# Two-layer modulated trunk with gMLP, sparse attention and squared-ReLU feed-forward

A Trainium2 kernel in Tile, and a series of changes to it. Each change is traced through the code, then its result is given.

The kernel sends 256 tokens, as two chunks of 128 rows, through a gMLP block, a feed-forward block, an attention block and a second feed-forward block. `drive` writes both chunks as generators, chunk 1 following chunk 0 at a distance set by `LAG`, so that each weight split into `hi` and `lo` by chunk 0 is used again by chunk 1 and then released. Between chunk 0's steps `bg_step` advances the `ada_vec` generators, which build the modulation columns and gate rows either in a `psY` tile on the tensor engine or in the single `accp` tile on the vector engine. Matmuls accumulate in `psY` and `psA`, transposes go through the two slots of `psT`, and the scalar and vector engines carry results back to SBUF. The framework derives all waits from the tiles' accesses and grants the slots of a tag in the order in which the code first writes its tiles.

## The inputs

The reference program's inputs, by name, type and shape:

~~~text
x: float32 [1, 256, 1024]
c: float32 [1, 1024]
ada_w: float32 [2, 1024, 6144]
ada_b: float32 [2, 6144]
norm_g: float32 [2, 4, 1024]
a_w_in: float32 [1, 1024, 2048]
a_ln_g: float32 [1, 1024]
a_ln_b: float32 [1, 1024]
a_w_s: float32 [1, 8, 128, 128]
a_b_s: float32 [1, 8, 128]
a_w_out: float32 [1, 1024, 1024]
kv_ada_w: float32 [1024, 2048]
kv_ada_b: float32 [2048]
kv_norm_g: float32 [1024]
kv_w: float32 [1024, 1536]
cmp_pos: float32 [2, 32, 64]
cmp_w1: float32 [2, 2048, 256]
cmp_b1: float32 [2, 256]
cmp_w2: float32 [2, 256, 64]
cmp_b2: float32 [2, 64]
b_w_in: float32 [1, 1024, 1072]
b_w_out: float32 [1, 1024, 1024]
ff_w_in: float32 [2, 1024, 4096]
ff_w_out: float32 [2, 4096, 1024]
~~~

## The kernel

This version passes the check below.

~~~python
from contextlib import ExitStack
import concourse.bass as bass
import concourse.tile as tile
from concourse import mybir
from concourse.masks import make_identity
from concourse._compat import with_exitstack
F32 = mybir.dt.float32
F32R = mybir.dt.float32r
AF = mybir.ActivationFunctionType
ALU = mybir.AluOpType
AX = mybir.AxisListType
PSUM = bass.MemoryType.PSUM
P = 128
D = 1024
KB = D // P
T = 256
FF = 4096
EPS = 1e-6
NEG = -1e30
RING = 7
LAG = 5
RATES = (1.5, 0.75, 0.9, 0.3)
@with_exitstack
def trunk(ctx: ExitStack, tc: tile.TileContext, x, c, ada_w, ada_b, norm_g, a_w_in, a_ln_g, a_ln_b,
          a_w_s, a_b_s, a_w_out, kv_ada_w, kv_ada_b, kv_norm_g, kv_w, cmp_pos, cmp_w1, cmp_b1,
          cmp_w2, cmp_b2, b_w_in, b_w_out, ff_w_in, ff_w_out, out):
    nc = tc.nc
    cp = ctx.enter_context(tc.tile_pool(name="cp", bufs=1))
    rawp = ctx.enter_context(tc.tile_pool(name="rawp", bufs=6))
    wp = ctx.enter_context(tc.tile_pool(name="wp", bufs=RING))
    hp = ctx.enter_context(tc.tile_pool(name="hp", bufs=2))
    accp = ctx.enter_context(tc.tile_pool(name="accp", bufs=1))
    tp = ctx.enter_context(tc.tile_pool(name="tp", bufs=4))
    rp = ctx.enter_context(tc.tile_pool(name="rp", bufs=3))
    gp = ctx.enter_context(tc.tile_pool(name="gp", bufs=2))
    sp = ctx.enter_context(tc.tile_pool(name="sp", bufs=14))
    psY = ctx.enter_context(tc.tile_pool(name="psY", bufs=4, space=PSUM))
    psA = ctx.enter_context(tc.tile_pool(name="psA", bufs=2, space=PSUM))
    psT = ctx.enter_context(tc.tile_pool(name="psT", bufs=2, space=PSUM))
    def tmp(name, dt=F32, shape=(P, D)):
        return tp.tile(list(shape), dt, tag="tmp", name=name)
    def pt_tile(name, dt=F32):
        return psT.tile([P, 512], dt, tag="t", name=name)
    def y_tile(name):
        return psY.tile([P, 512], F32, tag="y", name=name)
    def half(hf):
        return slice(hf * 512, hf * 512 + 512)
    def blocks(ap):
        return ap.rearrange("p (k q) -> p k q", q=P)
    xs = [cp.tile([P, D], F32, tag=f"x{ck}", name=f"x{ck}") for ck in range(2)]
    rows = tmp("rows", shape=(P, 2, P))
    nc.scalar.dma_start(rows[112:120, 0, :], c.rearrange("b (k p) -> (b k) p", p=P))
    nc.scalar.dma_start(rows[0:64, 0, :], norm_g.rearrange("l j (k p) -> (l j k) p", p=P))
    nc.scalar.dma_start(rows[64:72, 0, :], kv_norm_g.rearrange("(k p) -> k p", p=P))
    nc.scalar.dma_start(rows[72:80, 0, :], a_b_s.rearrange("l g t -> (l g) t"))
    nc.scalar.dma_start(rows[80:112, 0, :], cmp_pos.rearrange("j (o q) d -> (j o) (q d)", q=2))
    nc.scalar.dma_start(rows[0:96, 1, :], ada_b.rearrange("l (k p) -> (l k) p", p=P))
    nc.scalar.dma_start(rows[96:112, 1, :], kv_ada_b.rearrange("(k p) -> k p", p=P))
    ident = cp.tile([P, P], F32, tag="ident", name="ident")
    make_identity(nc, ident)
    identr = cp.tile([P, P], F32R, tag="identr", name="identr")
    nc.vector.tensor_copy(identr, ident)
    ones = cp.tile([P, P], F32, tag="ones", name="ones")
    nc.gpsimd.memset(ones, 1.0)
    mhalf = cp.tile([P, 1], F32, tag="mhalf", name="mhalf")
    nc.gpsimd.memset(mhalf, -0.5)
    sel = cp.tile([P, 2, P], F32, tag="sel", name="sel")
    nc.gpsimd.memset(sel, 0.0)
    for q in range(4):
        nc.gpsimd.memset(sel[32 * q:32 * q + 1, q % 2, :], 1.0)
    maskn = cp.tile([P, 2, P], F32R, tag="maskn", name="maskn")
    mk = tmp("mk", shape=(P, 2, P))
    nc.gpsimd.memset(mk, 0.0)
    nc.gpsimd.affine_select(out=mk, in_=mk, compare_op=ALU.is_ge, fill=NEG, base=0,
                            pattern=[[0, 2], [-1, P]], channel_multiplier=1)
    nc.vector.tensor_copy(maskn, mk)
    cval = cp.tile([P, 2, 16], F32, tag="cval", name="cval")
    cneg = cp.tile([P, 2, 16], F32, tag="cneg", name="cneg")
    nc.gpsimd.memset(cval, 1.0)
    nc.gpsimd.memset(cneg, 0.0)
    for t_, fill in ((cval, 0.0), (cneg, NEG)):
        nc.gpsimd.affine_select(out=t_, in_=t_, compare_op=ALU.is_ge, fill=fill, base=-31,
                                pattern=[[P, 2], [-16, 16]], channel_multiplier=1)
    pt = pt_tile("pt_rows")
    nc.tensor.transpose(pt[:, 0:120], rows[:120, 0, :], ident[:120, :120])
    nc.tensor.transpose(pt[:, 128:240], rows[:112, 1, :], ident[:112, :112])
    cols = cp.tile([P, 120], F32, tag="cols", name="cols")
    nc.vector.tensor_copy(cols, pt[:, 0:120])
    bcols = cp.tile([P, 112], F32, tag="bcols", name="bcols")
    nc.vector.tensor_copy(bcols, pt[:, 128:240])
    def ngcol(i):
        return cols[:, i * 8:(i + 1) * 8]
    bscol = cols[:, 72:80]
    poscol = cols[:, 80:112]
    cact = cp.tile([P, KB], F32, tag="cact", name="cact")
    nc.scalar.activation(cact, cols[:, 112:120], AF.Exp, scale=-1.0)
    nc.vector.tensor_scalar(cact, cact, 1.0, None, ALU.add)
    nc.vector.reciprocal(cact, cact)
    nc.vector.tensor_tensor(cact, cact, cols[:, 112:120], ALU.mult)
    cact32 = cp.tile([P, KB, 32], F32, tag="cact32", name="cact32")
    nc.vector.tensor_copy(cact32, cact[:, :, None].to_broadcast([P, KB, 32]))
    modcol = {}
    modrow = {}
    def ada_vec(key, w_ap, b_ap, bcol, kind, ng, on_pe):
        def raw_tile(kb):
            raw = rawp.tile([P, D], F32, tag="raw", name=f"aw_{key}_{kb}")
            nc.sync.dma_start(raw, w_ap[kb * P:(kb + 1) * P, :])
            return raw
        if on_pe:
            pv = y_tile(f"pv_{key}")
            if kind == "row":
                br = tmp(f"br_{key}")
                nc.sync.dma_start(br[0:1, :], b_ap)
                for hf in range(2):
                    nc.tensor.matmul(pv[32 * hf:32 * hf + 32, :], ones[0:1, 0:32], br[0:1, half(hf)],
                                     start=True, stop=False)
            for kb in range(KB):
                raw = raw_tile(kb)
                for hf in range(2):
                    q = 32 * (2 * (kb % 2) + hf)
                    nc.tensor.matmul(pv[q:q + 32, :], cact32[:, kb, :], raw[:, half(hf)],
                                     start=(kb == 1 or (kb == 0 and kind != "row")), stop=(kb >= KB - 2))
                yield
            rb = rp.tile([P, 512], F32, tag="r", name=f"rb_{key}")
            nc.scalar.activation(rb, pv, AF.Copy)
        else:
            acc = accp.tile([P, D], F32, tag="acc", name=f"acc_{key}")
            if kind == "row":
                nc.gpsimd.memset(acc, 0.0)
                nc.sync.dma_start(acc[0:1, :], b_ap)
            for kb in range(KB):
                raw = raw_tile(kb)
                cs = cact[:, kb:kb + 1]
                if kb == 0 and kind != "row":
                    nc.vector.tensor_scalar(acc, raw, cs, None, ALU.mult)
                else:
                    nc.vector.scalar_tensor_tensor(acc, raw, cs, acc, ALU.mult, ALU.add)
                yield
        if kind == "row":
            def finish():
                ngb = tmp(f"ngb_{key}")
                nc.sync.dma_start(ngb, ng.partition_broadcast(P))
                g = gp.tile([P, D], F32, tag="g", name=f"g_{key}")
                for hf in range(2):
                    pg = pt_tile(f"pg_{key}_{hf}")
                    if on_pe:
                        nc.tensor.matmul(pg, sel[:, hf, :], rb, start=True, stop=True)
                    else:
                        nc.tensor.matmul(pg, ones, acc[:, half(hf)], start=True, stop=True)
                    nc.vector.tensor_tensor(g[:, half(hf)], pg, ngb[:, half(hf)], ALU.mult)
                return g
            modrow[key] = finish()
        else:
            col = cp.tile([P, KB], F32, tag=f"col_{key}", name=f"col_{key}")
            if on_pe:
                pc = pt_tile(f"pc_{key}")
                for j in range(4):
                    nc.tensor.transpose(pc[:, j * P:(j + 1) * P], rb[:, j * P:(j + 1) * P], ident)
                nc.vector.tensor_reduce(col.rearrange("p (h j) -> p h j", h=2),
                                        pc.rearrange("p (j a h r) -> p h j a r", j=4, a=2, h=2)[:, :, :, :, 0],
                                        AX.X, ALU.add)
            else:
                for hf in range(2):
                    pc = pt_tile(f"pc_{key}_{hf}")
                    for j in range(4):
                        kb = hf * 4 + j
                        nc.tensor.transpose(pc[:, j * P:(j + 1) * P], acc[:, kb * P:(kb + 1) * P], ident)
                    nc.vector.tensor_reduce(col[:, hf * 4:hf * 4 + 4], blocks(pc), AX.X, ALU.add)
            nc.vector.tensor_tensor(col, col, bcols[:, bcol:bcol + 8], ALU.add)
            if ng is not None:
                nc.vector.scalar_tensor_tensor(col, col, 1.0, ng, ALU.add, ALU.mult)
            modcol[key] = col
        yield
    def ada_layer(l, idx, name, kind, ng, on_pe):
        return ada_vec(f"{name}{l}", ada_w[l, :, idx * D:(idx + 1) * D], ada_b[l:l + 1, idx * D:(idx + 1) * D],
                       l * 48 + idx * 8, kind, ng, on_pe)
    bg = [
        ada_layer(0, 0, "sh1", "col", None, True),
        ada_layer(0, 1, "sc1", "col", ngcol(0), True),
        ada_layer(0, 2, "g1", "row", norm_g[0, 1, :], True),
        ada_layer(0, 3, "sh2", "col", None, True),
        ada_layer(0, 4, "sc2", "col", ngcol(2), True),
        ada_layer(0, 5, "g2", "row", norm_g[0, 3, :], False),
        ada_vec("kvsh", kv_ada_w[:, 0:D], None, 96, "col", None, False),
        ada_vec("kvsc", kv_ada_w[:, D:2 * D], None, 104, "col", ngcol(8), False),
        ada_layer(1, 0, "sh1", "col", None, False),
        ada_layer(1, 1, "sc1", "col", ngcol(4), False),
        ada_layer(1, 2, "g1", "row", norm_g[1, 1, :], True),
        ada_layer(1, 3, "sh2", "col", None, True),
        ada_layer(1, 4, "sc2", "col", ngcol(6), True),
        ada_layer(1, 5, "g2", "row", norm_g[1, 3, :], False),
    ]
    starts = [0] * 5 + [1] * 5 + [2] * 3 + [3]
    phase = [0]
    def bg_step():
        while bg and starts[-len(bg)] <= phase[0]:
            try:
                next(bg[0])
                return
            except StopIteration:
                bg.pop(0)
    def need(*keys):
        while any(k not in modcol and k not in modrow for k in keys):
            bg_step()
    def gate_row(key):
        need(key)
        return modrow[key]
    wcache = {}
    def weight(key, dst_src):
        if key in wcache:
            return wcache.pop(key)
        raw = rawp.tile([P, D], F32, tag="raw", name=f"w_{key}")
        n = dst_src(raw)
        hi = wp.tile([P, D], F32R, tag="hi", name=f"wh_{key}")
        lo = wp.tile([P, D], F32R, tag="lo", name=f"wl_{key}")
        nc.scalar.activation(hi[:, :n], raw[:, :n], AF.Copy)
        nc.vector.tensor_tensor(lo[:, :n], raw[:, :n], hi[:, :n].bitcast(F32), ALU.subtract)
        wcache[key] = (hi, lo)
        return hi, lo
    def w512(key, w_ap, s, n0):
        def load(raw):
            nc.sync.dma_start(raw.rearrange("p (k n) -> p k n", k=2),
                              w_ap[s * 2 * P:(s + 1) * 2 * P, n0:n0 + 512].rearrange("(k p) n -> p k n", p=P))
            return D
        return weight(key, load)
    def w1024(key, w_ap, kb):
        def load(raw):
            nc.sync.dma_start(raw, w_ap[kb * P:(kb + 1) * P, :])
            return D
        return weight(key, load)
    def mm3(ps, hh, hl, wh, wl, start, stop):
        nc.tensor.matmul(ps, hh, wh, start=start, stop=False)
        nc.tensor.matmul(ps, hh, wl, start=False, stop=False)
        nc.tensor.matmul(ps, hl, wh, start=False, stop=stop)
    def split_out(hi, lo, src):
        nc.scalar.activation(hi, src, AF.Copy)
        nc.vector.tensor_tensor(lo, src, hi.bitcast(F32), ALU.subtract)
    def small(name, n=1):
        return sp.tile([P, 16], F32, tag="small", name=name)[:, :n]
    def rms_rstd(srcs, name):
        v = small(f"ms_{name}", 2)
        for hf in range(2):
            junk = rp.tile([P, 512], F32, tag="r", name=f"junk_{name}_{hf}")
            nc.scalar.activation(junk, srcs[hf], AF.Square, scale=1.0 / 32.0, accum_out=v[:, hf:hf + 1])
        rs = small(f"rs_{name}")
        nc.gpsimd.tensor_scalar(rs, v[:, 0:1], v[:, 1:2], EPS, ALU.add, ALU.add)
        nc.gpsimd.tensor_tensor(rs, rs, mhalf, ALU.pow)
        return rs
    def hpair(name):
        return (hp.tile([P, KB, P], F32R, tag="hh", name=f"hh_{name}"),
                hp.tile([P, KB, P], F32R, tag="hl", name=f"hl_{name}"))
    def modulated(name, parts, sh, sc):
        need(sh, sc)
        hh, hl = hpair(name)
        h = tmp(f"h_{name}")
        for hf in range(2):
            for j in range(4):
                kb = hf * 4 + j
                nc.vector.tensor_scalar(h[:, kb * P:(kb + 1) * P], parts[hf][:, j * P:(j + 1) * P],
                                        modcol[sc][:, kb:kb + 1], modcol[sh][:, kb:kb + 1], ALU.mult, ALU.add)
            split_out(hh[:, hf * 4:hf * 4 + 4, :], hl[:, hf * 4:hf * 4 + 4, :], blocks(h[:, half(hf)]))
        return hh, hl
    def normed(ck, name):
        x_ = xs[ck]
        rs = rms_rstd([x_[:, half(0)], x_[:, half(1)]], f"x{name}")
        xh = tmp(f"xh_{name}")
        parts = []
        for hf in range(2):
            nc.vector.tensor_scalar(xh[:, half(hf)], x_[:, half(hf)], rs, None, ALU.mult)
            pt = pt_tile(f"ptx_{name}_{hf}")
            for j in range(4):
                kb = hf * 4 + j
                nc.tensor.transpose(pt[:, j * P:(j + 1) * P], xh[:, kb * P:(kb + 1) * P], ident)
            parts.append(pt)
        return parts
    def residual(ck, y, gkey, name):
        g = gate_row(gkey)
        t = tmp(f"res_{name}")
        for hf in range(2):
            nc.vector.tensor_tensor(t[:, half(hf)], y[hf], g[:, half(hf)], ALU.mult)
        rs = rms_rstd(y, f"y{name}")
        for hf in range(2):
            q = half(hf)
            nc.vector.scalar_tensor_tensor(xs[ck][:, q], t[:, q], rs, xs[ck][:, q], ALU.mult, ALU.add)
    def proj512(ck, name, w_ap, n0, pair):
        hh, hl = pair
        pa = psA.tile([P, 512], F32, tag="a", name=f"pa_{name}_{n0}_{ck}")
        for s in range(4):
            wh, wl = w512(f"{name}_{n0}_{s}", w_ap, s, n0)
            for j in range(2):
                kb = 2 * s + j
                q = slice(j * 512, j * 512 + 512)
                mm3(pa, hh[:, kb, :], hl[:, kb, :], wh[:, q], wl[:, q], kb == 0, kb == KB - 1)
            yield pa
    def acc1024(y, hh, hl, wh, wl, start, stop):
        for hf in range(2):
            q = slice(hf * 512, hf * 512 + 512)
            mm3(y[hf], hh, hl, wh[:, q], wl[:, q], start, stop)
    def transpose_split(src, hh, hl, name):
        pt = pt_tile(f"pts_{name}")
        for j in range(4):
            nc.tensor.transpose(pt[:, j * P:(j + 1) * P], src[:, j * P:(j + 1) * P], ident)
        split_out(hh, hl, pt.rearrange("p (k q) -> p k q", q=P))
    def feed_forward(ck, l):
        nm = f"ff{l}_{ck}"
        pair = modulated(nm, normed(ck, nm), f"sh2{l}", f"sc2{l}")
        y = [y_tile(f"y_{nm}_{hf}") for hf in range(2)]
        parts = {}
        def stage_in(fb):
            pa = None
            for pa in proj512(ck, f"fi{l}", ff_w_in[l], fb * 512, pair):
                yield
            r = rp.tile([P, 512], F32, tag="r", name=f"r_{nm}_{fb}")
            nc.scalar.activation(r, pa, AF.Relu)
            nc.vector.tensor_tensor(r, pa, r, ALU.mult)
            hh = rp.tile([P, 4, P], F32R, tag="rh", name=f"rh_{nm}_{fb}", bufs=4)
            hl = rp.tile([P, 4, P], F32R, tag="rl", name=f"rl_{nm}_{fb}", bufs=4)
            transpose_split(r, hh, hl, f"{nm}_{fb}")
            parts[fb] = (hh, hl)
        yield from stage_in(0)
        for fb in range(8):
            if fb < 7:
                yield from stage_in(fb + 1)
            hh, hl = parts.pop(fb)
            for j in range(4):
                kb = fb * 4 + j
                wh, wl = w1024(f"fo{l}_{kb}", ff_w_out[l], kb)
                acc1024(y, hh[:, j, :], hl[:, j, :], wh, wl, kb == 0, kb == 31)
                yield
        residual(ck, y, f"g2{l}", nm)
    sgu = {}
    def sgu_setup(pool):
        lng = pool.tile([P, D], F32, tag="lng", name="lng", bufs=1)
        lnb = pool.tile([P, D], F32, tag="lnb", name="lnb", bufs=1)
        ws = tmp("ws", shape=(P, 8, P))
        nc.sync.dma_start(ws, a_w_s[0].rearrange("g t s -> t g s"))
        nc.sync.dma_start(lng, a_ln_g[0, :].partition_broadcast(P))
        nc.sync.dma_start(lnb, a_ln_b[0, :].partition_broadcast(P))
        nc.gpsimd.affine_select(out=ws, in_=ws, compare_op=ALU.is_ge, fill=0.0, base=0,
                                pattern=[[0, 8], [-1, P]], channel_multiplier=1)
        wsT = pool.tile([P, 8, P], F32, tag="wsT", name="wsT", bufs=1)
        for hf in range(2):
            pt = pt_tile(f"ptws_{hf}")
            for j in range(4):
                nc.tensor.transpose(pt[:, j * P:(j + 1) * P], ws[:, hf * 4 + j, :], ident)
            nc.vector.tensor_copy(wsT[:, hf * 4:hf * 4 + 4, :], pt.rearrange("p (k q) -> p k q", q=P))
        sgu.update(lng=lng, lnb=lnb, wsT=wsT)
    def gmlp(ck, pool):
        nm = f"mix0_{ck}"
        pair = modulated(nm, normed(ck, nm), "sh10", "sc10")
        v = pool.tile([P, D], F32, tag="v", name=f"v_{ck}")
        u = pool.tile([P, D], F32, tag="u", name=f"u_{ck}")
        mix = None
        for b in (2, 3, 0, 1):
            pa = None
            for pa in proj512(ck, "ain", a_w_in[0], b * 512, pair):
                yield
            dst = v if b >= 2 else u
            q = slice((b % 2) * 512, (b % 2) * 512 + 512)
            nc.scalar.activation(dst[:, q], pa, AF.Gelu_apprx_tanh)
            if b == 3:
                st = small(f"st_{ck}", 12)
                for hf in range(2):
                    nc.vector.bn_stats(st[:, hf * 6:hf * 6 + 6], v[:, hf * 512:hf * 512 + 512])
                mv = small(f"mv_{ck}", 2)
                nc.vector.bn_aggr(mv, st)
                rs = small(f"rs_ln_{ck}")
                nc.gpsimd.tensor_scalar(rs, mv[:, 1:2], EPS, None, ALU.add)
                nc.gpsimd.tensor_tensor(rs, rs, mhalf, ALU.pow)
                nc.vector.tensor_scalar(v, v, mv[:, 0:1], rs, ALU.subtract, ALU.mult)
                nc.vector.tensor_tensor(v, v, sgu["lng"], ALU.mult)
                nc.vector.tensor_tensor(v, v, sgu["lnb"], ALU.add)
                mix = [y_tile(f"mix_{ck}_{hf}") for hf in range(2)]
                for g in range(8):
                    nc.tensor.matmul(mix[g // 4][:, (g % 4) * P:(g % 4 + 1) * P], sgu["wsT"][:, g, :],
                                     v[:, g * P:(g + 1) * P], start=True, stop=True)
        for g in range(8):
            q = slice(g * P, (g + 1) * P)
            nc.vector.scalar_tensor_tensor(u[:, q], mix[g // 4][:, (g % 4) * P:(g % 4 + 1) * P], bscol[:, g:g + 1], u[:, q], ALU.add, ALU.mult)
        hh, hl = hpair(f"ao_{ck}")
        for hf in range(2):
            transpose_split(u[:, hf * 512:hf * 512 + 512], hh[:, hf * 4:hf * 4 + 4, :],
                            hl[:, hf * 4:hf * 4 + 4, :], f"ao_{ck}_{hf}")
        sgu[f"h{ck}"] = (hh, hl)
    def gmlp_out(ck):
        hh, hl = sgu[f"h{ck}"]
        y = [y_tile(f"y_mix0_{ck}_{hf}") for hf in range(2)]
        for kb in range(KB):
            wh, wl = w1024(f"aout_{kb}", a_w_out[0], kb)
            acc1024(y, hh[:, kb, :], hl[:, kb, :], wh, wl, kb == 0, kb == KB - 1)
            yield
        residual(ck, y, "g10", f"mix0_{ck}")
    at = {}
    def nsa_setup(pool):
        at["kT"] = pool.tile([P, 4, 2, 2, T], F32R, tag="kT", name="kT", bufs=1)
        at["V"] = pool.tile([P, 2, 2, 256], F32, tag="V", name="V", bufs=1)
        at["kT2"] = pool.tile([P, 2, 4, P], F32, tag="kT2", name="kT2", bufs=1)
        at["kcH"] = pool.tile([P, 4, 16], F32R, tag="kcH", name="kcH", bufs=1)
        at["kcL"] = pool.tile([P, 4, 16], F32R, tag="kcL", name="kcL", bufs=1)
        at["gate"] = [pool.tile([P, 16, 3], F32, tag=f"gate{i}", name=f"gate{i}", bufs=1) for i in range(2)]
    def keys_values(ck, pair, pool):
        kT, V, kT2 = at["kT"], at["V"], at["kT2"]
        tok = slice(ck * P, (ck + 1) * P)
        for blk in (0, 1, 2):
            pa = None
            for pa in proj512(ck, "kv", kv_w, blk * 512, pair):
                yield
            if blk:
                br = blk - 1
                ke = tmp(f"ke_{ck}_{br}", F32R, (P, 2, 4, 2, 64))
                kp = pa[:, 0:256].rearrange("p (g d) -> p g d", d=64)
                for dup in range(2):
                    nc.scalar.activation(ke[:, 0, :, dup, :], kp, AF.Copy)
                for dup in range(2):
                    nc.vector.tensor_tensor(ke[:, 1, :, dup, :], kp, ke[:, 0, :, dup, :].bitcast(F32), ALU.subtract)
                nc.scalar.activation(V[:, ck, br, :], pa[:, 256:512], AF.Copy)
                for hl in range(2):
                    pt = pt_tile(f"ptk_{ck}_{br}_{hl}", F32R)
                    for g in range(4):
                        nc.tensor.transpose(pt[:, g * P:(g + 1) * P],
                                            ke[:, hl, g, :, :].rearrange("p a d -> p (a d)"), identr)
                    nc.vector.tensor_copy(kT[:, :, hl, br, tok], pt.rearrange("p (g q) -> p g q", q=P))
            else:
                kd = tmp(f"kd_{ck}", F32, (P, 8, 2, 64))
                kp = pa.rearrange("p (g d) -> p g d", d=64)
                nc.scalar.activation(kd[:, :, 0, :], kp, AF.Copy)
                nc.vector.tensor_copy(kd[:, :, 1, :], kp)
                for j in range(2):
                    pt = pt_tile(f"ptc_{ck}_{j}")
                    for g in range(4):
                        nc.tensor.transpose(pt[:, g * P:(g + 1) * P],
                                            kd[:, j * 4 + g, :, :].rearrange("p a d -> p (a d)"), ident)
                    pv = pt.rearrange("p (g q two) -> p g q two", g=4, two=2)
                    nc.scalar.activation(kT2[0:64, j, :, ck * 64:ck * 64 + 64], pv[0:64, :, :, 0], AF.Copy)
                    nc.vector.tensor_copy(kT2[64:128, j, :, ck * 64:ck * 64 + 64], pv[64:128, :, :, 1])
                if ck == 1:
                    compress(pool)
    def compress(pool):
        kT2 = at["kT2"]
        w2r = pool.tile([P, 2, 2, 64], F32, tag="w2r", name="w2r", bufs=1)
        nc.scalar.dma_start(w2r, cmp_w2.rearrange("j (k p) d -> p j k d", p=P))
        w2k = pool.tile([P, 2, 2, 64], F32, tag="w2k", name="w2k", bufs=1)
        for dup in range(2):
            nc.gpsimd.tensor_copy(w2k[:, :, dup, :], w2r[:, 0, :, :])
        b1 = rp.tile([1, 2, 256], F32, tag="r", name="b1")
        nc.scalar.dma_start(b1, cmp_b1[None, :, :])
        b2c = pool.tile([P, 1], F32, tag="b2c", name="b2c", bufs=1)
        for dup in range(2):
            nc.scalar.dma_start(b2c[dup * 64:dup * 64 + 64, :], cmp_b2[0, :].rearrange("(d o) -> d o", o=1))
        b2r = pool.tile([P, 64], F32, tag="b2r", name="b2r", bufs=1)
        nc.scalar.dma_start(b2r, cmp_b2[1, :].partition_broadcast(P))
        ph = psA.tile([P, 512], F32, tag="a", name="ph")
        for oh in range(2):
            blk = []
            for j in range(2):
                bt = rp.tile([P, 8, 4, 15], F32, tag="rl", name=f"blk_{j}_{oh}", bufs=4)
                for i in range(8):
                    o = oh * 8 + i
                    nc.vector.tensor_scalar(bt[:, i, :, :], kT2[:, j, :, o:o + 113:8],
                                            poscol[:, j * 16 + o:j * 16 + o + 1], None, ALU.add)
                blk.append(bt)
            for q in range(2):
                for j in range(2):
                    raw = rawp.tile([P, 4, 256], F32, tag="raw", name=f"w1_{j}_{oh}_{q}")
                    k0 = (oh * 2 + q) * 512
                    nc.sync.dma_start(raw, cmp_w1[j, k0:k0 + 512, :].rearrange("(o p) n -> p o n", p=P))
                    for i in range(4):
                        nc.tensor.matmul(ph[64 * j:64 * j + 60, 0:256],
                                         blk[j][:, q * 4 + i, :, :].rearrange("p g c -> p (g c)"), raw[:, i, :],
                                         start=(oh == 0 and q == 0 and i == 0), stop=False)
        for j in range(2):
            nc.tensor.matmul(ph[64 * j:64 * j + 60, 0:256], ones[0:1, 0:60], b1[:, j, :], start=False, stop=True)
        hid = rp.tile([P, 256], F32, tag="r", name="hid")
        for j in range(2):
            nc.scalar.activation(hid[64 * j:64 * j + 60, :], ph[64 * j:64 * j + 60, 0:256], AF.Gelu_apprx_tanh)
        hk = pool.tile([P, 2, 4, 16], F32, tag="hk", name="hk", bufs=1)
        hv = [rp.tile([P, 4, 4, 32], F32, tag="rl", name=f"hv_{k}", bufs=4) for k in range(2)]
        nc.gpsimd.memset(hk, 0.0)
        for k in range(2):
            nc.gpsimd.memset(hv[k], 0.0)
        for k in range(2):
            for j in range(2):
                pt = pt_tile(f"pth_{k}_{j}")
                s = slice(64 * j, 64 * j + 60)
                nc.tensor.transpose(pt[:, 0:60], hid[s, k * P:(k + 1) * P], ident[s, s])
                src = pt[:, 0:60].rearrange("p (g c) -> p g c", g=4)
                if j == 0:
                    nc.vector.tensor_copy(hk[:, k, :, 0:15], src)
                else:
                    for h in range(4):
                        nc.vector.tensor_copy(hv[k][:, :, h, 0:15], src)
        pk = pt_tile("pk")
        for k in range(2):
            nc.tensor.matmul(pk[:, 0:64], w2k[:, k, :, :].rearrange("p a d -> p (a d)"),
                             hk[:, k, :, :].rearrange("p g c -> p (g c)"), start=(k == 0), stop=(k == 1))
        kc = pool.tile([P, 4, 16], F32, tag="kc", name="kc", bufs=1)
        nc.vector.tensor_scalar(kc, pk[:, 0:64].rearrange("p (g c) -> p g c", g=4), b2c, None, ALU.add)
        split_out(at["kcH"], at["kcL"], kc)
        pv = pt_tile("pv")
        for g in range(4):
            for k in range(2):
                nc.tensor.matmul(pv[:, g * 64:g * 64 + 64], hv[k][:, g, :, :].rearrange("p h c -> p (h c)"),
                                 w2r[:, 1, k, :], start=(k == 0), stop=(k == 1))
        at["vc"] = pool.tile([P, 4, 4, 64], F32, tag="kT2", name="vc", bufs=1)
        nc.gpsimd.memset(at["vc"], 0.0)
        for h in range(4):
            s = slice(32 * h, 32 * h + 32)
            nc.vector.tensor_tensor(at["vc"][s, :, h, :], pv[s, 0:256].rearrange("p (g d) -> p g d", g=4),
                                    b2r[s, None, :].to_broadcast([32, 4, 64]), ALU.add)
        at["cmp"] = True
    def queries(ck, pair, b, pool):
        pa = None
        for pa in proj512(ck, "bin", b_w_in[0], b * 512, pair):
            yield
        qs = tmp(f"qs_{ck}_{b}", F32R, (P, 8, 2, 64))
        qp = pa.rearrange("p (h d) -> p h d", d=64)
        nc.scalar.activation(qs[:, :, 0, :], qp, AF.Copy, scale=0.125)
        nc.vector.scalar_tensor_tensor(qs[:, :, 1, :], qp, 0.125, qs[:, :, 0, :].bitcast(F32), ALU.mult, ALU.subtract)
        for gg in range(2):
            qT = pool.tile([P, 4, P], F32R, tag="qT", name=f"qT_{ck}_{b}_{gg}", bufs=4)
            pt = pt_tile(f"ptq_{ck}_{b}_{gg}", F32R)
            for h in range(4):
                nc.tensor.transpose(pt[:, h * P:(h + 1) * P],
                                    qs[:, gg * 4 + h, :, :].rearrange("p a d -> p (a d)"), identr)
            nc.vector.tensor_copy(qT, pt.rearrange("p (h q) -> p h q", q=P))
            at[f"q{ck}_{b * 2 + gg}"] = qT
    def gates(ck, pair):
        hh, hl = pair
        def load(raw):
            nc.sync.dma_start(raw[:, 0:384].rearrange("p (k n) -> p k n", k=8),
                              b_w_in[0, :, 1024:1072].rearrange("(k p) n -> p k n", p=P))
            return 384
        wh, wl = weight("gate", load)
        pa = psA.tile([P, 512], F32, tag="a", name=f"pg_{ck}")
        for kb in range(KB):
            q = slice(kb * 48, kb * 48 + 48)
            mm3(pa[:, 0:48], hh[:, kb, :], hl[:, kb, :], wh[:, q], wl[:, q], kb == 0, kb == KB - 1)
        gt = at["gate"][ck].rearrange("p h r -> p (h r)")
        nc.scalar.activation(gt, pa[:, 0:48], AF.Exp, scale=-1.0)
        nc.vector.tensor_scalar(gt, gt, 1.0, None, ALU.add)
        nc.vector.reciprocal(gt, gt)
        yield
    def scores(ck, g, pool):
        kT = at["kT"]
        qT = at[f"q{ck}_{g}"]
        nk = (ck + 1) * P
        per = 2 - ck
        pr = [pool.tile([P, 2, nk], F32, tag=f"p{ck}", name=f"p_{ck}_{g}_{h}", bufs=5 - 2 * ck)
              if ck == 0 or h >= 2 else rp.tile([P, 2, nk], F32, tag="rl", name=f"p_{ck}_{g}_{h}", bufs=4)
              for h in range(4)]
        den = small(f"den_{ck}_{g}", 8)
        for h0 in range(0, 4, per):
            sc = psA.tile([P, per, 2, nk], F32, tag="a", name=f"sc_{ck}_{g}_{h0}")
            mx = small(f"mx_{ck}_{g}_{h0}", 2 * per)
            for i in range(per):
                for hl in range(2):
                    nc.tensor.matmul(sc[:, i, :, :], qT[:, h0 + i, :], kT[:, g, hl, :, 0:nk],
                                     start=(hl == 0), stop=False)
                nc.tensor.matmul(sc[:, i, :, ck * P:ck * P + P], identr, maskn, start=False, stop=True)
            nc.vector.tensor_reduce(mx.rearrange("p (i r) -> p i r", r=2), sc, AX.X, ALU.max, negate=True)
            for i in range(per):
                for br in range(2):
                    n = (h0 + i) * 2 + br
                    nc.scalar.activation(pr[h0 + i][:, br, :], sc[:, i, br, :], AF.Exp,
                                         bias=mx[:, 2 * i + br:2 * i + br + 1], accum_out=den[:, n:n + 1])
            for i in range(per):
                yield
        return pr, den
    def weighted(ck, g, pr, den, oT):
        V = at["V"]
        gate = at["gate"][ck]
        cf = small(f"cf_{ck}_{g}", 8)
        nc.vector.reciprocal(cf, den)
        nc.vector.tensor_tensor(cf.rearrange("p (h r) -> p h r", r=2), cf.rearrange("p (h r) -> p h r", r=2),
                                gate[:, 4 * g:4 * g + 4, 1:3], ALU.mult)
        o = oT[64 * (g % 2):64 * (g % 2) + 64, :]
        for br in range(2):
            for h in range(4):
                nc.vector.tensor_scalar(pr[h][:, br, :], pr[h][:, br, :], cf[:, h * 2 + br:h * 2 + br + 1],
                                        None, ALU.mult)
            for kc in range(ck + 1):
                pt = pt_tile(f"ptp_{ck}_{g}_{br}_{kc}")
                for h in range(4):
                    nc.tensor.transpose(pt[:, h * P:(h + 1) * P], pr[h][:, br, kc * P:(kc + 1) * P], ident)
                pT = rp.tile([P, 512], F32, tag="rh", name=f"pT_{ck}_{g}_{br}_{kc}", bufs=4)
                if kc == 1:
                    nc.vector.tensor_copy(pT, pt)
                else:
                    nc.scalar.activation(pT, pt, AF.Copy)
                nc.tensor.matmul(o, V[:, kc, br, g * 64:g * 64 + 64], pT, start=(br == 0 and kc == 0), stop=False)
    def attend_cmp(ck, p2, oT):
        gate = at["gate"][ck][:, 8 * p2:8 * p2 + 8, 0]
        cs = psA.tile([P, 8, 16], F32, tag="a", name=f"cs_{ck}_{p2}")
        for gg in range(2):
            g = 2 * p2 + gg
            qT = at[f"q{ck}_{g}"]
            for h in range(4):
                nc.tensor.matmul(cs[:, gg * 4 + h, :], qT[:, h, :], at["kcH"][:, g, :], start=True, stop=False)
                nc.tensor.matmul(cs[:, gg * 4 + h, :], qT[:, h, :], at["kcL"][:, g, :], start=False, stop=True)
        nm = f"{ck}_{p2}"
        shp = [P, 8, 16]
        sm = rp.tile(shp, F32, tag="r", name=f"sm_{nm}")
        nc.vector.tensor_tensor(sm, cs, cneg[:, None, ck, :].to_broadcast(shp), ALU.add)
        mx = small(f"cmx_{nm}", 8)
        nc.vector.tensor_reduce(mx, sm, AX.X, ALU.max)
        nc.vector.tensor_tensor(sm, sm, mx[:, :, None].to_broadcast(shp), ALU.subtract)
        nc.scalar.activation(sm, sm, AF.Exp)
        nc.vector.tensor_tensor(sm, sm, cval[:, None, ck, :].to_broadcast(shp), ALU.mult)
        den = small(f"cden_{nm}", 8)
        nc.vector.tensor_reduce(den, sm, AX.X, ALU.add)
        nc.vector.tensor_scalar(den, den, 0.5, None, ALU.max)
        nc.vector.reciprocal(den, den)
        nc.vector.tensor_tensor(den, den, gate, ALU.mult)
        pc = rp.tile([P, 8, 32], F32, tag="r", name=f"pc_{nm}")
        nc.gpsimd.memset(pc, 0.0)
        nc.vector.tensor_tensor(pc[:, :, 0:16], sm, den[:, :, None].to_broadcast(shp), ALU.mult)
        pt = pt_tile(f"ptcm_{nm}")
        for gg in range(2):
            nc.tensor.transpose(pt[:, gg * P:(gg + 1) * P],
                                pc[:, 4 * gg:4 * gg + 4, :].rearrange("p h c -> p (h c)"), ident)
        pcT = rp.tile([P, 2, P], F32, tag="rh", name=f"pcT_{nm}", bufs=4)
        nc.scalar.activation(pcT, pt[:, 0:256].rearrange("p (g q) -> p g q", q=P), AF.Copy)
        for gg in range(2):
            for h in range(4):
                nc.tensor.matmul(oT[64 * gg:64 * gg + 64, h * P:(h + 1) * P], at["vc"][:, 2 * p2 + gg, h, :],
                                 pcT[:, gg, :], start=False, stop=(h == 3))
    def nsa(ck, pool):
        nm = f"mix1_{ck}"
        parts = normed(ck, nm)
        xT = tmp(f"xT_{nm}")
        for hf in range(2):
            nc.scalar.activation(xT[:, half(hf)], parts[hf], AF.Copy)
        kvpair = modulated(f"kv_{ck}", parts, "kvsh", "kvsc")
        yield from keys_values(ck, kvpair, pool)
        bpair = modulated(f"b_{ck}", [xT[:, half(0)], xT[:, half(1)]], "sh11", "sc11")
        yield from gates(ck, bpair)
        hh = hl = None
        for p2 in range(2):
            yield from queries(ck, bpair, p2, pool)
            oT = y_tile(f"oT_{ck}_{p2}")
            for gg in range(2):
                pr, den = yield from scores(ck, 2 * p2 + gg, pool)
                weighted(ck, 2 * p2 + gg, pr, den, oT)
            while "cmp" not in at:
                yield "wait"
            attend_cmp(ck, p2, oT)
            if p2 == 0:
                o0 = oT
            else:
                hh, hl = hpair(f"o_{ck}")
                for i, o in enumerate((o0, oT)):
                    split_out(hh[:, 4 * i:4 * i + 4, :], hl[:, 4 * i:4 * i + 4, :], blocks(o))
            yield
        at[f"o{ck}"] = (hh, hl)
    def nsa_out(ck):
        hh, hl = at[f"o{ck}"]
        y = [y_tile(f"y_mix1_{ck}_{hf}") for hf in range(2)]
        for p2 in range(2):
            for h in range(4):
                kb = p2 * 4 + h
                def load(raw):
                    for gp2 in range(2):
                        r0 = ((2 * p2 + gp2) * 4 + h) * 64
                        nc.sync.dma_start(raw[gp2 * 64:gp2 * 64 + 64, :], b_w_out[0, r0:r0 + 64, :])
                    return D
                wh, wl = weight(f"bout_{kb}", load)
                acc1024(y, hh[:, kb, :], hl[:, kb, :], wh, wl, kb == 0, kb == KB - 1)
                yield
        residual(ck, y, "g11", f"mix1_{ck}")
    def drive(stages):
        gens = [stages(0), stages(1)]
        done = [False, False]
        pos = [0, 0]
        waiting = False
        credit = 0.0
        while not all(done):
            if not done[0] and (done[1] or (pos[0] - pos[1] <= LAG and not waiting)):
                ck = 0
            else:
                ck = 1
            try:
                if next(gens[ck]) == "wait":
                    waiting = "cmp" not in at
                    continue
                waiting = waiting and "cmp" not in at
                pos[ck] += 1
            except StopIteration:
                done[ck] = True
            if ck == 0:
                credit += RATES[phase[0]]
                while credit >= 1.0:
                    credit -= 1.0
                    bg_step()
    state = {}
    def chunk(ck):
        if ck == 0:
            phase[0] = 0
        yield from gmlp(ck, sgu_pool)
        if ck == 1:
            sgu_cm.__exit__(None, None, None)
        yield from gmlp_out(ck)
        if ck == 0:
            phase[0] = 1
        yield from feed_forward(ck, 0)
        if ck == 0:
            phase[0] = 2
            state["cm"] = tc.tile_pool(name="nsa", bufs=1)
            state["np"] = state["cm"].__enter__()
            nsa_setup(state["np"])
        yield from nsa(ck, state["np"])
        if ck == 1:
            state["cm"].__exit__(None, None, None)
        yield from nsa_out(ck)
        if ck == 0:
            phase[0] = 3
        yield from feed_forward(ck, 1)
        for hf in range(2):
            nc.sync.dma_start(out[0, ck * P:(ck + 1) * P, half(hf)], xs[ck][:, half(hf)])
        yield
    for ck in range(2):
        nc.sync.dma_start(xs[ck], x[0, ck * P:(ck + 1) * P, :])
    need("sh10", "sc10")
    sgu_cm = tc.tile_pool(name="sgu", bufs=2)
    sgu_pool = sgu_cm.__enter__()
    sgu_setup(sgu_pool)
    drive(chunk)
_INS = ['x', 'c', 'ada_w', 'ada_b', 'norm_g', 'a_w_in', 'a_ln_g', 'a_ln_b', 'a_w_s', 'a_b_s', 'a_w_out',
        'kv_ada_w', 'kv_ada_b', 'kv_norm_g', 'kv_w', 'cmp_pos', 'cmp_w1', 'cmp_b1', 'cmp_w2', 'cmp_b2',
        'b_w_in', 'b_w_out', 'ff_w_in', 'ff_w_out']
_OUTS = [((1, 256, 1024), 'float32')]
def kernel(**inputs):
    import numpy as _np
    import concourse.bacc as _bacc
    import concourse.tile as _tile
    from concourse import mybir as _mybir
    from concourse.bass_utils import run_bass_kernel_spmd as _run
    nc = _bacc.Bacc("TRN2", target_bir_lowering=False, num_devices=1)
    arrays, args = {}, []
    for name in _INS:
        a = _np.ascontiguousarray(inputs[name])
        arrays[f"in_{name}_dram"] = a
        args.append(nc.dram_tensor(f"in_{name}_dram", a.shape, _mybir.dt.from_np(a.dtype), kind="ExternalInput").ap())
    for i, (shape, dtype) in enumerate(_OUTS):
        dt = _mybir.dt.from_np(_np.dtype(dtype))
        args.append(nc.dram_tensor(f"out_{i}_dram", shape, dt, kind="ExternalOutput").ap())
    with _tile.TileContext(nc) as tc:
        trunk(tc, *args)
    r = _run(nc, [arrays], core_ids=[0])
    return r.results[0]["out_0_dram"]
~~~

## The check

Each version is built for the chip and then run in the instruction-level simulator with its race detector on. The run must end, and the outputs must be finite and agree with the reference within bounds. A version can fail by a data race (a PSUM bank conflict among them), a semaphore race, a deadlock, NaN or inf, wrong values, a read of memory that it has not written, or a refusal by the build. The simulator fills memory that was never written with NaN and refuses most reads of bytes that still belong to an earlier tile. Tile gives a tile its slot at its first write; tiles of one tag take their slots in the order in which the code first writes them, while other ready work may be reordered; a deadlock over slots is found when the kernel is built.

## Change 1, to the kernel above

~~~diff
--- before.py
+++ after.py
@@ -19,6 +19,7 @@
 NEG = -1e30
 RING = 7
 LAG = 5
+ADA_PE = {"sh10", "sc10", "g10", "sh20", "g11", "sh21", "sc21"}
 RATES = (1.5, 0.75, 0.9, 0.3)
 @with_exitstack
 def trunk(ctx: ExitStack, tc: tile.TileContext, x, c, ada_w, ada_b, norm_g, a_w_in, a_ln_g, a_ln_b,
@@ -312,7 +313,7 @@
                 yield
             r = rp.tile([P, 512], F32, tag="r", name=f"r_{nm}_{fb}")
             nc.scalar.activation(r, pa, AF.Relu)
-            nc.vector.tensor_tensor(r, pa, r, ALU.mult)
+            nc.scalar.activation(r, r, AF.Square)
             hh = rp.tile([P, 4, P], F32R, tag="rh", name=f"rh_{nm}_{fb}", bufs=4)
             hl = rp.tile([P, 4, P], F32R, tag="rl", name=f"rl_{nm}_{fb}", bufs=4)
             transpose_split(r, hh, hl, f"{nm}_{fb}")
@@ -354,6 +355,9 @@
         for b in (2, 3, 0, 1):
             pa = None
             for pa in proj512(ck, "ain", a_w_in[0], b * 512, pair):
+                if ck == 0 and not sgu:
+                    nc.sync.dma_start(xs[1], x[0, P:2 * P, :])
+                    sgu_setup(sgu_pool)
                 yield
             dst = v if b >= 2 else u
             q = slice((b % 2) * 512, (b % 2) * 512 + 512)
~~~

This adds an unused `ADA_PE` set, squares `r` on the scalar engine instead of multiplying `pa` by `r`, and puts a guarded `xs[1]` load and `sgu_setup` call inside `gmlp`. Two things are to be checked: whether `sgu_setup` and the `xs[1]` load each take effect once before their readers, and whether `r` squared in place equals `pa` times its Relu.

`sgu_setup(sgu_pool)` still stands before `drive(chunk)` and ends with `sgu.update(lng=lng, lnb=lnb, wsT=wsT)`. The dict holds three keys when chunk 0 first meets `if ck == 0 and not sgu:`, so the condition is false at all 16 `proj512` yields of each chunk. Both tiles of `xs` are loaded by `for ck in range(2):` before `drive` writes any `normed`. The load and the setup are therefore each written once, ahead of their readers. `ADA_PE` is read by no line.

`nc.scalar.activation(r, pa, AF.Relu)` leaves max(pa, 0) in `r`, and `nc.scalar.activation(r, r, AF.Square)` squares that value. For a positive element both forms give pa·pa; for any other element both give 0.

Source and destination are the same [128, 512] pattern, so each element feeds only its own result. The tracked accesses to `r` put the square after the Relu and the four transposes after the square. `pa` loses its second reader, so its `psA` slot is held no longer than in the version it starts from.

Verdict: it passes the check.

Result: the version passed the check.

## Change 2, on top of change 1

~~~diff
--- before.py
+++ after.py
@@ -20,6 +20,7 @@
 RING = 7
 LAG = 5
 ADA_PE = {"sh10", "sc10", "g10", "sh20", "g11", "sh21", "sc21"}
+RA = (8, 0.5)
 RATES = (1.5, 0.75, 0.9, 0.3)
 @with_exitstack
 def trunk(ctx: ExitStack, tc: tile.TileContext, x, c, ada_w, ada_b, norm_g, a_w_in, a_ln_g, a_ln_b,
@@ -176,20 +177,20 @@
         return ada_vec(f"{name}{l}", ada_w[l, :, idx * D:(idx + 1) * D], ada_b[l:l + 1, idx * D:(idx + 1) * D],
                        l * 48 + idx * 8, kind, ng, on_pe)
     bg = [
-        ada_layer(0, 0, "sh1", "col", None, True),
-        ada_layer(0, 1, "sc1", "col", ngcol(0), True),
-        ada_layer(0, 2, "g1", "row", norm_g[0, 1, :], True),
-        ada_layer(0, 3, "sh2", "col", None, True),
-        ada_layer(0, 4, "sc2", "col", ngcol(2), True),
-        ada_layer(0, 5, "g2", "row", norm_g[0, 3, :], False),
-        ada_vec("kvsh", kv_ada_w[:, 0:D], None, 96, "col", None, False),
-        ada_vec("kvsc", kv_ada_w[:, D:2 * D], None, 104, "col", ngcol(8), False),
-        ada_layer(1, 0, "sh1", "col", None, False),
-        ada_layer(1, 1, "sc1", "col", ngcol(4), False),
-        ada_layer(1, 2, "g1", "row", norm_g[1, 1, :], True),
-        ada_layer(1, 3, "sh2", "col", None, True),
-        ada_layer(1, 4, "sc2", "col", ngcol(6), True),
-        ada_layer(1, 5, "g2", "row", norm_g[1, 3, :], False),
+        ada_layer(0, 0, "sh1", "col", None, "sh10" in ADA_PE),
+        ada_layer(0, 1, "sc1", "col", ngcol(0), "sc10" in ADA_PE),
+        ada_layer(0, 2, "g1", "row", norm_g[0, 1, :], "g10" in ADA_PE),
+        ada_layer(0, 3, "sh2", "col", None, "sh20" in ADA_PE),
+        ada_layer(0, 4, "sc2", "col", ngcol(2), "sc20" in ADA_PE),
+        ada_layer(0, 5, "g2", "row", norm_g[0, 3, :], "g20" in ADA_PE),
+        ada_vec("kvsh", kv_ada_w[:, 0:D], None, 96, "col", None, "kvsh" in ADA_PE),
+        ada_vec("kvsc", kv_ada_w[:, D:2 * D], None, 104, "col", ngcol(8), "kvsc" in ADA_PE),
+        ada_layer(1, 0, "sh1", "col", None, "sh11" in ADA_PE),
+        ada_layer(1, 1, "sc1", "col", ngcol(4), "sc11" in ADA_PE),
+        ada_layer(1, 2, "g1", "row", norm_g[1, 1, :], "g11" in ADA_PE),
+        ada_layer(1, 3, "sh2", "col", None, "sh21" in ADA_PE),
+        ada_layer(1, 4, "sc2", "col", ngcol(6), "sc21" in ADA_PE),
+        ada_layer(1, 5, "g2", "row", norm_g[1, 3, :], "g21" in ADA_PE),
     ]
     starts = [0] * 5 + [1] * 5 + [2] * 3 + [3]
     phase = [0]
@@ -423,7 +424,7 @@
                     for g in range(4):
                         nc.tensor.transpose(pt[:, g * P:(g + 1) * P],
                                             ke[:, hl, g, :, :].rearrange("p a d -> p (a d)"), identr)
-                    nc.vector.tensor_copy(kT[:, :, hl, br, tok], pt.rearrange("p (g q) -> p g q", q=P))
+                    nc.scalar.activation(kT[:, :, hl, br, tok], blocks(pt), AF.Copy)
             else:
                 kd = tmp(f"kd_{ck}", F32, (P, 8, 2, 64))
                 kp = pa.rearrange("p (g d) -> p g d", d=64)
@@ -526,7 +527,7 @@
             for h in range(4):
                 nc.tensor.transpose(pt[:, h * P:(h + 1) * P],
                                     qs[:, gg * 4 + h, :, :].rearrange("p a d -> p (a d)"), identr)
-            nc.vector.tensor_copy(qT, pt.rearrange("p (h q) -> p h q", q=P))
+            nc.scalar.activation(qT, blocks(pt), AF.Copy)
             at[f"q{ck}_{b * 2 + gg}"] = qT
     def gates(ck, pair):
         hh, hl = pair
@@ -691,7 +692,7 @@
             except StopIteration:
                 done[ck] = True
             if ck == 0:
-                credit += RATES[phase[0]]
+                credit += RATES[phase[0]] if phase[0] or pos[0] > RA[0] else RA[1]
                 while credit >= 1.0:
                     credit -= 1.0
                     bg_step()
@@ -721,12 +722,10 @@
         for hf in range(2):
             nc.sync.dma_start(out[0, ck * P:(ck + 1) * P, half(hf)], xs[ck][:, half(hf)])
         yield
-    for ck in range(2):
-        nc.sync.dma_start(xs[ck], x[0, ck * P:(ck + 1) * P, :])
+    nc.sync.dma_start(xs[0], x[0, 0:P, :])
     need("sh10", "sc10")
     sgu_cm = tc.tile_pool(name="sgu", bufs=2)
     sgu_pool = sgu_cm.__enter__()
-    sgu_setup(sgu_pool)
     drive(chunk)
 _INS = ['x', 'c', 'ada_w', 'ada_b', 'norm_g', 'a_w_in', 'a_ln_g', 'a_ln_b', 'a_w_s', 'a_b_s', 'a_w_out',
         'kv_ada_w', 'kv_ada_b', 'kv_norm_g', 'kv_w', 'cmp_pos', 'cmp_w1', 'cmp_b1', 'cmp_w2', 'cmp_b2',
~~~

This picks the `ada_vec` path by `ADA_PE`, slows early background steps with `RA`, copies `kT` and `qT` on the scalar engine, and leaves `xs[1]` and `sgu_setup` to the guarded branch in `gmlp`. Two things are to be checked: whether `xs[1]` and the `sgu` tiles are written before every reader, and whether `psY` and `accp` slots free up under the new paths and pacing.

`sgu` is empty in chunk 0's first step, so the first `proj512` yield in `gmlp` writes the load of `xs[1]` and calls `sgu_setup`, whose `sgu.update(...)` closes the branch. Chunk 1 starts when `pos[0] - pos[1]` reaches 6, so its `normed` comes later. `lng`, `lnb` and `wsT` are first read eight yields in, at `b == 3`. Every reader has its writer ahead.

`gmlp` takes 16 steps of chunk 0 and `gmlp_out` 8. At credit 0.5 for eight steps and 1.5 afterwards, `g10` ends in step 12, `sh20` in 18, `sc20` in 24. Tag `y` is written `pv_g10`, `mix_0` (step 9), `pv_sh20` (12), `mix_1` (after 14), `y_mix0_0` (17), `y_mix0_1` (after 22). `mix_0` is freed by chunk 0's own projections and `pv_sh20` by `rb_sh20`; neither needs `mix_1`, so the slots turn over, and the last two pairs fill exactly four.

`acc_sc20` is the first `accp` tile. Its transposes into `pc_sc20_0` and `pc_sc20_1` stand in step 24, before step 25's `normed` takes both `psT` slots, so `acc_g20` gets the slot.

Verdict: it passes the check.

Result: the version passed the check.

## Change 3, on top of change 2

~~~diff
--- before.py
+++ after.py
@@ -20,8 +20,7 @@
 RING = 7
 LAG = 5
 ADA_PE = {"sh10", "sc10", "g10", "sh20", "g11", "sh21", "sc21"}
-RA = (8, 0.5)
-RATES = (1.5, 0.75, 0.9, 0.3)
+RATES = (1.0, 0.75, 0.9, 0.3)
 @with_exitstack
 def trunk(ctx: ExitStack, tc: tile.TileContext, x, c, ada_w, ada_b, norm_g, a_w_in, a_ln_g, a_ln_b,
           a_w_s, a_b_s, a_w_out, kv_ada_w, kv_ada_b, kv_norm_g, kv_w, cmp_pos, cmp_w1, cmp_b1,
@@ -314,7 +313,7 @@
                 yield
             r = rp.tile([P, 512], F32, tag="r", name=f"r_{nm}_{fb}")
             nc.scalar.activation(r, pa, AF.Relu)
-            nc.scalar.activation(r, r, AF.Square)
+            nc.vector.tensor_tensor(r, pa, r, ALU.mult)
             hh = rp.tile([P, 4, P], F32R, tag="rh", name=f"rh_{nm}_{fb}", bufs=4)
             hl = rp.tile([P, 4, P], F32R, tag="rl", name=f"rl_{nm}_{fb}", bufs=4)
             transpose_split(r, hh, hl, f"{nm}_{fb}")
@@ -527,7 +526,7 @@
             for h in range(4):
                 nc.tensor.transpose(pt[:, h * P:(h + 1) * P],
                                     qs[:, gg * 4 + h, :, :].rearrange("p a d -> p (a d)"), identr)
-            nc.scalar.activation(qT, blocks(pt), AF.Copy)
+            nc.vector.tensor_copy(qT, pt.rearrange("p (h q) -> p h q", q=P))
             at[f"q{ck}_{b * 2 + gg}"] = qT
     def gates(ck, pair):
         hh, hl = pair
@@ -692,7 +691,7 @@
             except StopIteration:
                 done[ck] = True
             if ck == 0:
-                credit += RATES[phase[0]] if phase[0] or pos[0] > RA[0] else RA[1]
+                credit += RATES[phase[0]]
                 while credit >= 1.0:
                     credit -= 1.0
                     bg_step()
@@ -726,6 +725,7 @@
     need("sh10", "sc10")
     sgu_cm = tc.tile_pool(name="sgu", bufs=2)
     sgu_pool = sgu_cm.__enter__()
+    sgu_setup(sgu_pool)
     drive(chunk)
 _INS = ['x', 'c', 'ada_w', 'ada_b', 'norm_g', 'a_w_in', 'a_ln_g', 'a_ln_b', 'a_w_s', 'a_b_s', 'a_w_out',
         'kv_ada_w', 'kv_ada_b', 'kv_norm_g', 'kv_w', 'cmp_pos', 'cmp_w1', 'cmp_b1', 'cmp_w2', 'cmp_b2',
~~~

This drops `RA` for a first rate of 1.0, moves the Relu squaring and the `qT` copy to the vector engine, and calls `sgu_setup` before `drive(chunk)`. Two things are to be checked: whether `psY` slots for `pv`, `mix` and `y` can be granted in written order at that rate, and whether `xs[1]` is still loaded before the second chunk's `normed` reads it.

Tag `y` is written `pv_g10`, `mix_0`, `pv_sh20`, `mix_1`, `y_mix0_0`, `y_mix0_1`. `sc20` is not in `ADA_PE` and uses `accp`, so the two last pairs have the four slots to themselves. The early `sgu_setup` fills `sgu`, so the guarded load of `xs[1]` is never written and chunk 1's `normed` would read unwritten bytes. That fault needs a run; the circle below stops the build first.

`gmlp` and `gmlp_out` take 16 + 8 steps, so 24 background steps have passed: 9 for `g10`, 9 for `sh20`, 6 for `sc20`. In step 25 `normed(ck, nm)` writes `ptx_ff0_0_0` and `ptx_ff0_0_1`, filling both `psT` slots. Only then does `need(sh, sc)` write the last three steps of `sc20`, the last of which writes `pc_sc20_0`.

`pc_sc20_0` waits for a `t` slot. Both `ptx` tiles wait for the `tensor_scalar` that takes `modcol[sc]`, and that column is reduced from `pc_sc20_0`. `acc_sc20` is kept for the same transposes, so `acc_g20` waits too. No slot can be freed.

Verdict: it deadlocks.

Result: the version deadlocked.

~~~text
DeadlockException: Deadlock detected!
Tile acc_g20_1060 (needed by I-1061, InstMemset from kernel.py::130) is waiting for a slot of tag 'acc' of pool 'accp' (bufs=1); all of that tag's slots are held by acc_sc20_814.
Tile pc_sc20_0_998 (needed by I-999, InstMatmult from kernel.py::168) is waiting for a slot of tag 't' of pool 'psT' (bufs=2); all of that tag's slots are held by ptx_ff0_0_0_980, ptx_ff0_0_1_986.
Tile aw_g20_5_1251 (needed by I-1252, InstDMACopy from kernel.py::108) is waiting for a slot of tag 'raw' of pool 'rawp' (bufs=6); all of that tag's slots are held by aw_g20_0_1063, aw_g20_1_1084, aw_g20_2_1105, aw_g20_3_1157, aw_g20_4_1230, w_fi0_512_3_1239.
[cut]
~~~

## Change 4, to the kernel above

~~~diff
--- before.py
+++ after.py
@@ -6,6 +6,8 @@
 from concourse._compat import with_exitstack
 F32 = mybir.dt.float32
 F32R = mybir.dt.float32r
+I32 = mybir.dt.int32
+BF16 = mybir.dt.bfloat16
 AF = mybir.ActivationFunctionType
 ALU = mybir.AluOpType
 AX = mybir.AxisListType
@@ -62,8 +64,6 @@
     nc.vector.tensor_copy(identr, ident)
     ones = cp.tile([P, P], F32, tag="ones", name="ones")
     nc.gpsimd.memset(ones, 1.0)
-    mhalf = cp.tile([P, 1], F32, tag="mhalf", name="mhalf")
-    nc.gpsimd.memset(mhalf, -0.5)
     sel = cp.tile([P, 2, P], F32, tag="sel", name="sel")
     nc.gpsimd.memset(sel, 0.0)
     for q in range(4):
@@ -237,15 +237,27 @@
         nc.vector.tensor_tensor(lo, src, hi.bitcast(F32), ALU.subtract)
     def small(name, n=1):
         return sp.tile([P, 16], F32, tag="small", name=name)[:, :n]
+    def rsqrt(v, name, mult=1.0):
+        y = small(f"rs_{name}")
+        t = small(f"rt_{name}")
+        e = small(f"re_{name}")
+        nc.vector.tensor_scalar(y.bitcast(I32), v.bitcast(I32), 1, None, ALU.logical_shift_right)
+        nc.vector.tensor_scalar(y.bitcast(I32), y.bitcast(I32), -1, 0x5F3759DF, ALU.mult, ALU.add)
+        nc.vector.tensor_scalar(t, y, v, y, ALU.mult, ALU.mult)
+        nc.vector.tensor_scalar(t, t, -0.5, 1.5, ALU.mult, ALU.add)
+        nc.vector.tensor_tensor(y, y, t, ALU.mult)
+        nc.vector.tensor_scalar(e, y, v, y, ALU.mult, ALU.mult)
+        nc.vector.tensor_scalar(t, e, 0.375 * mult, -1.25 * mult, ALU.mult, ALU.add)
+        nc.vector.tensor_scalar(t, t, e, 1.875 * mult, ALU.mult, ALU.add)
+        nc.vector.tensor_tensor(y, y, t, ALU.mult)
+        return y
     def rms_rstd(srcs, name):
         v = small(f"ms_{name}", 2)
         for hf in range(2):
             junk = rp.tile([P, 512], F32, tag="r", name=f"junk_{name}_{hf}")
-            nc.scalar.activation(junk, srcs[hf], AF.Square, scale=1.0 / 32.0, accum_out=v[:, hf:hf + 1])
-        rs = small(f"rs_{name}")
-        nc.gpsimd.tensor_scalar(rs, v[:, 0:1], v[:, 1:2], EPS, ALU.add, ALU.add)
-        nc.gpsimd.tensor_tensor(rs, rs, mhalf, ALU.pow)
-        return rs
+            nc.scalar.activation(junk, srcs[hf], AF.Square, accum_out=v[:, hf:hf + 1])
+        nc.vector.tensor_scalar(v[:, 0:1], v[:, 0:1], v[:, 1:2], D * EPS, ALU.add, ALU.add)
+        return rsqrt(v[:, 0:1], name, 32.0)
     def hpair(name):
         return (hp.tile([P, KB, P], F32R, tag="hh", name=f"hh_{name}"),
                 hp.tile([P, KB, P], F32R, tag="hl", name=f"hl_{name}"))
@@ -364,9 +376,9 @@
                     nc.vector.bn_stats(st[:, hf * 6:hf * 6 + 6], v[:, hf * 512:hf * 512 + 512])
                 mv = small(f"mv_{ck}", 2)
                 nc.vector.bn_aggr(mv, st)
-                rs = small(f"rs_ln_{ck}")
-                nc.gpsimd.tensor_scalar(rs, mv[:, 1:2], EPS, None, ALU.add)
-                nc.gpsimd.tensor_tensor(rs, rs, mhalf, ALU.pow)
+                ve = small(f"ve_{ck}")
+                nc.vector.tensor_scalar(ve, mv[:, 1:2], EPS, None, ALU.add)
+                rs = rsqrt(ve, f"ln_{ck}")
                 nc.vector.tensor_scalar(v, v, mv[:, 0:1], rs, ALU.subtract, ALU.mult)
                 nc.vector.tensor_tensor(v, v, sgu["lng"], ALU.mult)
                 nc.vector.tensor_tensor(v, v, sgu["lnb"], ALU.add)
@@ -667,6 +679,7 @@
                 acc1024(y, hh[:, kb, :], hl[:, kb, :], wh, wl, kb == 0, kb == KB - 1)
                 yield
         residual(ck, y, "g11", f"mix1_{ck}")
+    rate = [1.0]
     def drive(stages):
         gens = [stages(0), stages(1)]
         done = [False, False]
@@ -687,7 +700,7 @@
             except StopIteration:
                 done[ck] = True
             if ck == 0:
-                credit += RATES[phase[0]]
+                credit += rate[0]
                 while credit >= 1.0:
                     credit -= 1.0
                     bg_step()
~~~

This replaces the GpSimd `pow` with a vector-engine `rsqrt` built from a bit-level guess and refinement, and paces `drive` by a constant `rate[0]` of 1.0. Two things are to be checked: whether `rsqrt`, with its integer steps and factor of 32, meets the reference bounds, and whether tiles of tags `small` and `y` all get slots in written order at the new pace.

`rms_rstd` adds `D * EPS` to the plain sum of squares, and `rsqrt` with 32.0 gives 32/sqrt(sum + 1024·EPS) = 1/sqrt(sum/1024 + EPS). Integer arithmetic rounds to fp32 (the Trainium skill, "VectorE: DVE Perf Modes"), far below the guess's 3.4 % error; the Newton and cubic steps leave about 1e-8. Its `small` tiles end with their own use.

With one background step per chunk 0 step, `g10` takes 1 to 9 and `sh20` 10 to 18. `pv_sc20` is written after step 19, behind `y_mix0_0` (17) and ahead of `y_mix0_1` (after 22). `y_mix0_1_0` takes the fourth `y` slot; `y_mix0_1_1` waits.

Chunk 1 therefore cannot finish `aout_0`, seven `hi` slots keep `aout_0` to `aout_6`, and `wh_aout_7` waits. The `y_mix0_0` pair needs `aout_7`. `pv_sc20` needs `rb_sc20`, tag `r`, written behind the `junk` tiles of chunk 0's `residual`, which read that pair. The circle closes. A second one, `pc_sc20` behind both `ptx_ff0_0` tiles in `psT`, lies after that `residual` and is never reached.

Verdict: it deadlocks.

Result: the version deadlocked.

~~~text
DeadlockException: Deadlock detected!
Tile wh_aout_7_984 (needed by I-986, InstActivation from kernel.py::216) is waiting for a slot of tag 'hi' of pool 'wp' (bufs=7); all of that tag's slots are held by wh_aout_0_793, wh_aout_1_815, wh_aout_2_845, wh_aout_3_868, wh_aout_4_890, wh_aout_5_912, wh_aout_6_962.
Tile y_mix0_1_1_953 (needed by I-957, InstMatmult from kernel.py::232) is waiting for a slot of tag 'y' of pool 'psY' (bufs=4); all of that tag's slots are held by pv_sc20_855, y_mix0_0_0_789, y_mix0_0_1_790, y_mix0_1_0_952.
Tile aw_g20_4_1207 (needed by I-1208, InstDMACopy from kernel.py::107) is waiting for a slot of tag 'raw' of pool 'rawp' (bufs=6); all of that tag's slots are held by w_aout_7_982, w_fi0_0_0_1095, w_fi0_0_1_1119, w_fi0_0_2_1140, w_fi0_0_3_1161, w_fi0_512_0_1195.
[cut]
~~~
